# A change to a kernel

A Trainium2 kernel in raw Bass. Each change is traced through the code before it is run; then its result is given, and at the end why.

## The inputs

From the reference program:

~~~python
D_MODEL = 1024
BATCH = 1
SEQ = 4096
DEPTH = 1
CHUNK = 64
HEAD_DIM = 64
A_HEADS = 8
A_LEFT_CHUNKS = 8
A_BAND = (A_LEFT_CHUNKS + 1) * CHUNK
REL_CLIP = 128
B_HEADS = 8
B_KV_HEADS = 2
WINDOW = 128
B_LEFT_CHUNKS = WINDOW // CHUNK - 1
ROPE_THETA = 500000.0
ROT_DIM = HEAD_DIM // 4
D_A = A_HEADS * HEAD_DIM
D_B = B_HEADS * HEAD_DIM
D_BKV = B_KV_HEADS * HEAD_DIM
D_MIX = D_A + D_B
IN_SPLITS = (D_A, D_A, D_A, D_A, D_B, D_BKV, D_BKV, D_B)
D_IN = sum(IN_SPLITS)
PLE_DIM = 256
DN_ALPHA = (2 * DEPTH) ** 0.25
DN_BETA = (8 * DEPTH) ** -0.25
LN_EPS = 1e-5
kernel_name = "hybrid_chunked_relbias_swa_sink_deepnorm"
_drawn_inputs = setup_inputs
def setup_inputs(seed: int = 0) -> dict:
    key = jax.random.key(seed)
    ks = jax.random.split(key, 12)
    f32 = jnp.float32
    x = jax.random.normal(ks[0], (BATCH, SEQ, D_MODEL), f32)
    p = jax.random.normal(ks[1], (DEPTH, BATCH, SEQ, PLE_DIM), f32)
    positions = jnp.broadcast_to(jnp.arange(SEQ, dtype=jnp.int32)[None, :], (BATCH, SEQ))
    col_scales = (1.0, 1.0, DN_BETA, 1.0, 1.0, 1.0, DN_BETA, 1.0)
    col_scale = jnp.concatenate([jnp.full((n,), sc, f32) for n, sc in zip(IN_SPLITS, col_scales)])
    w_in = jax.random.normal(ks[2], (DEPTH, D_MODEL, D_IN), f32) * (D_MODEL ** -0.5) * col_scale
    rel_bias = jax.random.normal(ks[3], (DEPTH, A_HEADS, 2 * REL_CLIP + 1), f32) * 0.1
    sinks = jax.random.normal(ks[4], (DEPTH, B_HEADS), f32) * 0.5
    w_out = jax.random.normal(ks[5], (DEPTH, D_MIX, D_MODEL), f32) * (D_MIX ** -0.5) * DN_BETA
    ln_g = 1.0 + 0.02 * jax.random.normal(ks[6], (DEPTH, D_MODEL), f32)
    ln_b = 0.02 * jax.random.normal(ks[7], (DEPTH, D_MODEL), f32)
    w_ple_proj = jax.random.normal(ks[8], (DEPTH, PLE_DIM, D_MODEL), f32) * (PLE_DIM ** -0.5)
    w_ple_gate = jax.random.normal(ks[9], (DEPTH, D_MODEL, D_MODEL), f32) * (D_MODEL ** -0.5)
    return {"x": x, "p": p, "positions": positions, "w_in": w_in, "rel_bias": rel_bias,
            "sinks": sinks, "w_out": w_out, "ln_g": ln_g, "ln_b": ln_b,
            "w_ple_proj": w_ple_proj, "w_ple_gate": w_ple_gate}
def setup_inputs(seed=0):
    import zlib
    import numpy as np
    out = dict(_drawn_inputs(seed))
    spreads = {}
    factors = {'rel_bias': 22.336, 'sinks': 31.967, 'w_out': 2.887, 'ln_g': 7.508, 'ln_b': 7.858}
    for name, (base, spread) in spreads.items():
        noise = np.random.default_rng([zlib.crc32(name.encode()), seed]).standard_normal(out[name].shape)
        drawn = base * np.exp(spread * noise) if base else spread * noise
        out[name] = __import__('jax').numpy.asarray(drawn.astype(out[name].dtype))
    for name, factor in factors.items():
        out[name] = (out[name] * factor).astype(out[name].dtype)
    return out
~~~

## The kernel

This version passes the check below. Parts that the changes do not touch are left out, as marked.

~~~python
import numpy as np
import concourse.bass as bass
from concourse import mybir
from contextlib import ExitStack
D_MODEL, SEQ, CHUNK, HEAD = 1024, 4096, 64, 64
A_HEADS, A_LEFT, REL_CLIP = 8, 8, 128
B_HEADS, B_KV = 8, 2
THETA, ROT = 500000.0, 16
PLE = 256
LN_EPS = 1e-5
ALPHA = 2.0 ** 0.25
SCALE = HEAD ** -0.5
# ... lines 13 to 26 left out
NT = SEQ // P
# ... lines 28 to 31 left out
PART = NT // PARTS
# ... lines 33 to 35 left out
A_TURN = 2 * NT
# ... lines 37 to 53 left out
def a_unit(turn, i, lag):
    v = i - lag
    if v >= A_TURN or (v < 0 and isinstance(turn, int) and turn == 0):
        return None
    return A_TURN * turn + v, v % A_TURN // NT, v % NT
def build(nc, xT, x, pT, pos, w_in, rel_rev, sinks, w_out, w_gate, w_ple, ln_g, ln_b, rope_const, out):
# ... lines 60 to 62 left out
    with ctx:
        def sem(name):
            return ctx.enter_context(nc.semaphore(name))
# ... lines 66 to 99 left out
        av = sb("av", [P, 2, NT, P], f32r)
# ... lines 101 to 131 left out
        lng, lnb = (sb(n, [P, D_MODEL]) for n in ("lng", "lnb"))
        h = sb("h", [P, 3, D_MODEL])
        stage.close()
        setup = sem("setup")
        ident_ready = sem("ident_ready")
        consts_loaded = sem("consts_loaded")
        setup_stored = sem("setup_stored")
        setup_step = sem("setup_step")
        bias_stored = sem("bias_stored")
        p_over, b_over = sem("p_over"), sem("b_over")
        x_loaded = [sem(f"x_loaded{i}") for i in range(X_RING)]
        x_hi_done, x_split = sem("x_hi_done"), sem("x_split")
        w_loaded = sem("w_loaded")
        w_hi_done, w_split = sem("w_hi_done"), sem("w_split")
        acc_done, acc_free = sem("acc_done"), sem("acc_free")
        unit_act = sem("unit_act")
        unit_stored = [sem(f"unit_stored{i}") for i in range(2)]
        bq_stored = [sem(f"bq_stored{i}") for i in range(2)]
        rope_row, rope_step, rope_done = sem("rope_row"), sem("rope_step"), sem("rope_done")
        trig_loaded = [sem(f"trig_loaded{i}") for i in range(2)]
        first_loaded = [sem(f"first_loaded{i}") for i in range(PARTS)]
        job_loaded = [sem(f"job_loaded{i}") for i in range(2)]
        scores_done, scores_used = sem("scores_done"), sem("scores_used")
        shift_ready, exp_done, recip_ready = sem("shift_ready"), sem("exp_done"), sem("recip_ready")
        normed = [sem(f"normed{i}") for i in range(2)]
        probsT_done, probsT_hi, probsT_split = sem("probsT_done"), sem("probsT_hi"), sem("probsT_split")
        values_done, y_low_ready, y_summed = sem("values_done"), sem("y_low_ready"), sem("y_summed")
        y_gated = sem("y_gated")
        gate_loaded = [sem(f"gate_loaded{i}") for i in range(QSLOTS)]
        y_stored = [sem(f"y_stored{i}") for i in range(QSLOTS)]
        bq_loaded = [sem(f"bq_loaded{i}") for i in range(JB)]
        bk_loaded, bv_loaded = ([sem(f"{n}_loaded{i}") for i in range(2)] for n in ("bk", "bv"))
        bscores_done, bmax_done, bshift_ready = sem("bscores_done"), sem("bmax_done"), sem("bshift_ready")
        bexp_done, bden_step, bnormed = sem("bexp_done"), sem("bden_step"), sem("bnormed")
        bprobsT_done, bprobsT_hi, bprobsT_split = sem("bprobsT_done"), sem("bprobsT_hi"), sem("bprobsT_split")
        bv_done = sem("bv_done")
        bv_ready = sem("bv_ready")
        bvalues_done, by_low_ready, by_summed = sem("bvalues_done"), sem("by_low_ready"), sem("by_summed")
        by_gated = sem("by_gated")
        bgate_loaded = [sem(f"bgate_loaded{i}") for i in range(2)]
        by_stored = [sem(f"by_stored{i}") for i in range(2)]
        cw_loaded = [sem(f"cw_loaded{i}") for i in range(STRIPS)]
        cw_hi_done, cw_split = sem("cw_hi_done"), sem("cw_split")
        ln_loaded = sem("ln_loaded")
        y_loaded, p_loaded = ([sem(f"{n}_loaded{i}") for i in range(2)] for n in ("y", "p"))
        xn_loaded = sem("xn_loaded")
        y_hi_done, y_split = sem("y_hi_done"), sem("y_split")
        p_hi_done, p_split = sem("p_hi_done"), sem("p_split")
        mix_done, h_done = sem("mix_done"), sem("h_done")
        hT_done, hT_hi_done, hT_split = sem("hT_done"), sem("hT_hi_done"), sem("hT_split")
        ple_done, gate_done, sig_done = sem("ple_done"), sem("gate_done"), sem("sig_done")
# ... lines 183 to 188 stand in the diff
            return range(2 * r, 2 * r + 2) if units == 4 and r < 2 else range(r, r + 1) if units == 8 and r < 4 else ()
        def x_after(r):
            return range(2 * (r - 1), 2 * r + (2 if r == 7 else 0)) if r > 0 else ()
        def wait_head(eng, turn, s, t):
            if isinstance(turn, int) and turn == 0 and s == 0:
                if t % PART == 0:
                    eng.wait_ge(first_loaded[t // PART], 16 * (9 if t == 0 else 7))
            elif t == 0:
                eng.wait_ge(job_loaded[s], 144 * (turn + s))
        block = ctx.enter_context(nc.Block())
        @block.sync
        def _(sp):
            for sm in (*unit_stored, *bq_stored, *y_stored, *by_stored, *out_stored):
                sp.sem_inc(sm, 16)
            def load_panel(col, width):
                sp.dma_start(w_raw[:, :, 0:width],
                             w_in[:, bass.ds(col, width)].rearrange("(k p) n -> p k n", p=P)).then_inc(w_loaded, 16)
            load_panel(COL_QK, PW)
            def store_unit(unit, slot, dst, n=2):
                sp.wait_ge(acc_free, unit + 9)
                src = stage_out[:, slot, 0:n, :]
                if n == 1:
                    src = stage_out[:, slot, 0, :]
                sp.dma_start(dst, src).then_inc(unit_stored[slot], 16)
            def load_x_piece(half, c):
                j, kp = c // 4, c % 4
                sp.wait_ge(x_split, half * X_CHUNKS + max(c - X_RING + 1, 0) + 2)
                sp.dma_start(x_raw[:, c % X_RING, :, :],
                             xT[2 * kp * P:2 * kp * P + 2 * P, half * HALF + j * TB:half * HALF + j * TB + TB]
                             .rearrange("(k p) t -> p k t", p=P)).then_inc(x_loaded[c % X_RING], 16)
            def load_bias(head, s, done):
                for r0, n in ((0, 192), (64, 256)):
                    sp.dma_start(bias[r0:r0 + 64, s, NBW - 256:NBW - 256 + n],
                                 bias_q_d[bass.ds(head * P + r0, 64), 0:n]).then_inc(done, 16)
            def load_job(head, s, piece, done, t0=0, t1=NT):
                cols = slice(t0 * P, t1 * P)
                if piece < 4:
                    dst, c, r0 = ((aq_hi, 0, 0), (aq_hi, 0, HEAD), (aq_lo, 1, 0), (aq_lo, 1, HEAD))[piece]
                    sp.dma_start(dst[r0:r0 + HEAD, s, cols].bitcast(f32), qk_d[c, bass.ds(head * HEAD, HEAD), cols]
                                 ).then_inc(done, 16)
                elif piece < 6:
                    c = piece - 4
                    sp.dma_start(ak[c * HEAD:c * HEAD + HEAD, s, cols].bitcast(f32),
                                 qk_d[c, bass.ds(D_A + head * HEAD, HEAD), cols]).then_inc(done, 16)
                else:
                    sp.dma_start(av[:, s, t0:t1, :].bitcast(f32),
                                 v_d[cols, bass.ds(head, 1), :, :].rearrange("(t p) h c d -> p t (h c d)", p=P)
                                 ).then_inc(done, 16)
            def first_head(part):
                for piece in range(7):
                    load_job(0, 0, piece, first_loaded[part], part * PART, (part + 1) * PART)
# ... lines 240 to 350 left out
            def stage_a(it, load_next):
                for s in range(2):
                    quad0 = 16 * it + 8 * s
                    head = 2 * it + s
                    more = load_next or s == 0
                    for q in range(QUADS):
# ... lines 357 to 361 left out
                        elif more:
                            load_gate(head + 1, q + QSLOTS - QUADS)
                        if q == 0 and more:
                            load_job(head + 1, 1 - s, 4, job_loaded[1 - s])
                            load_job(head + 1, 1 - s, 5, job_loaded[1 - s])
                        if q == 1 and more:
                            load_job(head + 1, 1 - s, 6, job_loaded[1 - s])
                        if q == QUADS - 2 and load_next:
                            sp.wait_ge(scores_used, A_TURN * it + NT * s + NT + 1)
# ... lines 371 to 376 left out
                        if not more:
# ... lines 378 to 383 left out
                            if q == QUADS - 2:
                                sp.wait_ge(scores_used, A_HEADS * NT + 1)
# ... lines 386 to 408 left out
                sp.wait_ge(by_gated, u + 1)
                sp.dma_start(g_b[:, u % 2, :, :], gated_rows(g_d, u)).then_inc(bgate_loaded[u % 2], 16)
            load_bgate(0)
            load_bk(0, 1)
            load_bv(0, 1)
            strips = ([w_out[k * P:k * P + P, :] for k in range(KT)] + [w_gate[k * P:k * P + P, :] for k in range(KT)]
                      + [w_ple[k * P:k * P + P, :] for k in range(2)])
            def load_strip(n):
                sp.dma_start(strip[:, n % STRIPS, :], strips[n]).then_inc(cw_loaded[n % STRIPS], 16)
            def load_tile(t, s):
                sp.dma_start(y_raw[:, s, :, :], y_d[:, bass.ds(t * P, P)].rearrange("(k p) t -> p k t", p=P)
                             ).then_inc(y_loaded[s], 16)
                sp.dma_start(p_raw[:, s, :, :], pT[:, bass.ds(t * P, P)].rearrange("(k p) t -> p k t", p=P)
                             ).then_inc(p_loaded[s], 16)
            def load_x(t):
                sp.dma_start(x_nat[:, :], x[bass.ds(t * P, P), :]).then_inc(xn_loaded, 16)
            def more_strips(n0, count):
                for n in range(n0, n0 + count):
                    sp.wait_ge(cw_split, n - STRIPS + 1)
                    load_strip(n)
            GROUP = 2 * B_UNITS
            strip_steps = [step for step in range(5 * B_ALL // 8, B_ALL) if step % 4 in (1, 2)][:STRIPS]
            for step in range(B_ALL + B_DRAIN - 1):
                group, since = step // GROUP, step % GROUP
                if step % 4 == 3 and group + 1 < 4:
                    sp.wait_ge(bscores_done, step + 1)
                    load_bq(group + 1, since // 4, 0)
                if step % 4 == 0 and 0 < step < 3 * GROUP + 1:
                    load_bq((step - 1) // GROUP + 1, (step - 1) % GROUP // 4, 1)
                if group in (1, 2) and since in (1, 2):
                    load_bk(1, group - 1, (since - 1,))
                if group in (1, 2) and since == 5:
                    sp.wait_ge(bv_done, B_UNITS * group)
                    load_bv(1, group - 1)
                if step in strip_steps:
                    load_strip(strip_steps.index(step))
                u = step - B_DRAIN + 1
                if u == B_ALL - 3:
                    sp.wait_ge(bvalues_done, B_ALL)
                    for stored in by_stored:
                        sp.wait_ge(stored, 16 * (3 * GROUP // 2 + 1))
                    load_tile(0, 0)
                if u == B_ALL - 2:
                    more_strips(STRIPS + DRAIN_LOADS, 2)
                if u >= 0:
                    if u + 1 < B_ALL:
                        load_bgate(u + 1)
                    sp.wait_ge(by_gated, u + 3)
                    sp.dma_start(gated_rows(y_d, u), y_b[:, u % 2, :, :, :].rearrange("p h c q -> p h (c q)")
                                 ).then_inc(by_stored[u % 2], 16)
# ... lines 459 to 466 stand in the diff
            load_tile(1, 1)
            more_strips(STRIPS + DRAIN_LOADS + 3, len(strips) - STRIPS - DRAIN_LOADS - 3)
            sp.wait_ge(by_stored[0], 16 * 33)
            sp.wait_ge(by_stored[1], 16 * 33)
            sp.sem_inc(b_over, 1)
            sp.wait_ge(cw_split, len(strips))
# ... lines 473 to 491 stand in the diff
        def _(pool):
            pool.memset(ident[:, :], 0.0).then_inc(setup_step, 1)
            pool.wait_ge(setup_step, 1)
            pool.affine_select(out=ident[:, :], in_=ident[:, :], compare_op=ALU.not_equal, fill=1.0, base=0,
                               pattern=[[-1, P]], channel_multiplier=1).then_inc(ident_ready, 1)
            pool.dma_start(rope_c[:, :], rope_const).then_inc(consts_loaded, 16)
            for g in range(SEQ // TB):
                pool.dma_start(work[ROT * g:ROT * g + ROT, 0, :].bitcast(i32),
                               bass.AP(tensor=pos.tensor, offset=TB * g, ap=[[0, ROT], [1, TB]])
                               ).then_inc(consts_loaded, 16)
            pool.dma_start(bias_row[:, 127:384], rel_rev).then_inc(consts_loaded, 16)
            for hd in range(2):
                pool.dma_start(sink_sb[64 * hd:64 * hd + 64, 0, :],
                               bass.AP(tensor=sinks.tensor, offset=4 * hd, ap=[[0, 64], [1, 4]]),
                               ).then_inc(consts_loaded, 16)
            pool.wait_ge(setup, 3)
            for g in range(8):
                for c in range(2):
                    pool.dma_start(trig_d[c, :, TB * g:TB * g + TB], swap[16 * g:16 * g + 16, c, :]
                                   ).then_inc(setup_stored, 16)
            pool.dma_start(bias_d[:, 0:384], bias_row[:, :]).then_inc(setup_stored, 16)
            pool.wait_ge(setup_stored, 16 * 17)
            pool.dma_start(bias_q_d.rearrange("(h q) c -> h q c", q=P),
                           bass.AP(tensor=bias_d.tensor, offset=127, ap=[[384, A_HEADS], [-1, P], [1, 256]])
                           ).then_inc(bias_stored, 16)
            pool.memset(credit[:, 1:2], 0.0).then_inc(by_gated, 2)
            with pool.Fori(0, QUADS * A_HEADS // QSLOTS) as it:
                for s in range(QSLOTS):
                    pool.wait_ge(y_summed, 2 * QSLOTS * it + 2 * s + 4)
                    pool.wait_ge(gate_loaded[s], 16 * it + 16)
                    pool.tensor_tensor(y_a[:, s, :], y_a[:, s, :], g_a[:, s, :], ALU.mult).then_inc(y_gated, 1)
            with pool.Fori(0, 32) as it:
                for s in range(2):
                    pool.wait_ge(by_summed, 2 * it + s + 4)
                    pool.wait_ge(bgate_loaded[s], 16 * it + 16)
                    yb = y_b[:, s, :, :, :].rearrange("p h c q -> p (h c q)")
                    pool.tensor_tensor(yb, yb, g_b[:, s, :, :].rearrange("p h t -> p (h t)"),
                                       ALU.mult).then_inc(by_gated, 1)
            pool.wait_ge(ln_loaded, 32)
            def scale_shift(t, slot):
                pool.wait_ge(normalized, t + 1)
                pool.tensor_tensor(h[:, slot, :], h[:, slot, :], lng[:, :], ALU.mult).then_inc(scaled, 1)
                pool.wait_ge(scaled, t + 1)
                pool.tensor_tensor(h[:, slot, :], h[:, slot, :], lnb[:, :], ALU.add).then_inc(shifted, 1)
            with pool.Fori(0, 10) as it:
# ... lines 537 to 543 stand in the diff
            def split_w(panel, i, slot, width=PW):
                if i == 0:
                    act.wait_ge(w_loaded, 16 * (panel + 1))
                act.activation(w_hi[:, slot, 2 * i:2 * i + 2, 0:width], w_raw[:, 2 * i:2 * i + 2, 0:width],
                               ACT.Copy).then_inc(w_hi_done, 1)
            def split_x(half, c):
                slot = c % X_RING
                in_half = len(range(slot, X_CHUNKS, X_RING))
                act.wait_ge(x_loaded[slot], 16 * (half * in_half + c // X_RING + 1))
                act.activation(x_hi[:, 2 * (c % 4):2 * (c % 4) + 2, (c // 4) * TB:(c // 4) * TB + TB],
                               x_raw[:, slot, :, :], ACT.Copy).then_inc(x_hi_done, 1)
            for i in range(4):
                split_w(0, i, 0)
            for half in range(2):
                base = half * UNITS
                pbase = half * PANELS
                if half == 0:
                    for c in range(X_CHUNKS):
                        split_x(0, c)
                    act.wait_ge(setup, 1)
                    act.activation(swap[:, 1, :], work[:, 1, :], ACT.Sin)
                    act.activation(swap[:, 0, :], work[:, 1, :], ACT.Sin, scale=0.5).then_inc(setup, 1)
                def before(unit, slot):
                    act.wait_ge(acc_done, unit + 1)
                    act.wait_ge(unit_stored[slot], 8 * unit - 8 * slot + 16)
                def split_unit(unit, r):
                    before(unit, r % 2)
                    act.activation(stage_out[:, r % 2, 0, :].bitcast(f32r), psum[:, r % 8, :],
                                   ACT.Copy).then_inc(unit_act, 1)
                def panel(w, slot, units, next_width, unit_fn, last=False):
                    for r in range(units):
                        unit_fn(r)
                        for i in split_after(r, units):
                            if not last or half == 0:
                                split_w(pbase + w + 1, i, 1 - slot, next_width)
                        if last and half == 0:
                            for c in x_after(r):
                                split_x(1, c)
                with act.Fori(0, 2) as it:
                    for s in range(2):
                        def fn(r):
                            split_unit(base + 16 * it + 8 * s + r, r)
                        panel(2 * it + s, s, 8, PW, fn)
                with act.Fori(0, 2) as it:
                    for s in range(2):
                        def fn(r):
                            unit = base + 32 + 16 * it + 8 * s + r
                            act.wait_ge(acc_done, unit + 1)
                            act.wait_ge(acc_free, unit + 7)
                            act.activation(work[:, r % 2, :], psum[:, r % 8, :], ACT.Sigmoid).then_inc(unit_act, 1)
                        panel(4 + 2 * it + s, s, 8, PW, fn)
# ... lines 595 to 644 left out
                unit = a_unit(it, i, 3)
                if unit and unit[2] % 8 not in VECTOR_NORMS:
                    u, s, t = unit
                    n, r = min(BAND, t + 1), t % RING
                    act.wait_ge(recip_ready, u + 1)
                    act.activation(prob[:, r, NBW - n * P:NBW], prob[:, r, NBW - n * P:NBW], ACT.Copy,
                                   scale=a_col(A_RECIP, r)).then_inc(normed[0], 1)
            for i in range(A_TURN):
                a_step(0, i)
            with act.Fori(1, A_HEADS // 2) as it:
                for i in range(A_TURN):
                    a_step(it, i)
            for i in range(A_TURN, A_TURN + A_DRAIN):
                a_step(A_HEADS // 2 - 1, i)
            def b_step(step):
                u = step - 1
                if 0 <= u < B_ALL:
                    act.wait_ge(bshift_ready, u + 1)
                    pair, s, i = b_unit(u)
                    q = u % 4
                    for c in range(4):
                        lo = CHUNK if s == 0 and i == 0 and c == 0 else 0
                        act.activation(prob_b[:, q, c, lo:P], psum[:, u % 2, c * P + lo:c * P + P], ACT.Exp,
                                       bias=small[:, 16 + 4 * q + c:17 + 4 * q + c], scale=SCALE,
                                       accum_out=small[:, 32 + 4 * q + c:33 + 4 * q + c])
                    act.activation(small[:, 48 + 4 * q:52 + 4 * q], small[:, 16 + 4 * q:20 + 4 * q], ACT.Exp,
                                   bias=sink_sb[:, 0, pair:pair + 1], scale=1.0).then_inc(bexp_done, 1)
                u = step - 4
                if 0 <= u < B_ALL:
                    act.wait_ge(bprobsT_done, u + 1)
                    act.activation(ptb_hi[:, u % 4, :, :].rearrange("p c q -> p (c q)"), psum[:, 2 + u % 2, :],
                                   ACT.Copy).then_inc(bprobsT_hi, 1)
                u = step - 4
                if 0 <= u < B_ALL and u % 2 == 0:
                    act.wait_ge(bv_done, u // 2 + 1)
                    act.activation(v_b[:, u // 2 % 4, :, :].rearrange("p c d -> p (c d)"), psum[:, 7, :],
                                   ACT.Copy).then_inc(bv_ready, 1)
                u = step - 7
                if 0 <= u < B_ALL:
                    act.wait_ge(bvalues_done, u + 1)
                    act.wait_ge(by_summed, u + 2)
                    act.activation(yb_low[:, u % 2, :], psum[HEAD:P, 4 + u % 3, :], ACT.Copy).then_inc(by_low_ready, 1)
            strips = ([(wo_hi, k) for k in range(KT)] + [(wg_hi, k) for k in range(KT)] + [(wp_hi, k) for k in range(2)])
            def strip_hi(n):
                dst, k = strips[n]
                act.wait_ge(cw_loaded[n % STRIPS], 16 * (n // STRIPS + 1))
                if n == KT:
                    act.wait_ge(bv_done, B_ALL // 2)
                act.activation(dst[:, k, :], strip[:, n % STRIPS, :], ACT.Copy).then_inc(cw_hi_done, 1)
            for step in range(B_ALL + B_DRAIN):
# ... lines 695 to 708 stand in the diff
                act.wait_ge(hT_done, t + 1)
                act.activation(hT_hi[:, :, :].rearrange("p k t -> p (k t)"),
                               psum[:, 2:4, :].rearrange("p a b -> p (a b)"), ACT.Copy).then_inc(hT_hi_done, 1)
            def sigmoid(t):
                act.wait_ge(gate_done, t + 1)
                act.wait_ge(h2_done, t + 1)
                act.activation(sg[:, :], psum[:, 4:6, :].rearrange("p a b -> p (a b)"), ACT.Sigmoid).then_inc(sig_done, 1)
# ... lines 716 to 730 stand in the diff
                    t = 2 * it + s
                    y_tile_hi(t + 2, s)
                    p_tile_hi(t + 2, s)
                    sigmoid(t)
                    hT_tile_hi(t + 1)
                    root(t)
            sigmoid(30)
            hT_tile_hi(31)
            root(30)
            sigmoid(31)
            root(31)
        @block.vector
        def _(dve):
            dve.memset(credit[:, 2:3], 0.0).then_inc(acc_free, 8)
            dve.memset(credit[:, 3:4], 0.0).then_inc(x_split, 2)
            dve.memset(credit[:, 4:5], 0.0).then_inc(probsT_split, 2)
            dve.memset(credit[:, 5:6], 0.0).then_inc(y_summed, 2)
            dve.memset(credit[:, 6:7], 0.0).then_inc(by_summed, 3)
            for sm in (rope_done, scores_used, h2_done, ple_gated):
                dve.sem_inc(sm, 1)
            dve.memset(trig[:, :, 0, :], 1.0).then_inc(rope_step, 1)
            dve.memset(trig[:, :, 1, :], 0.0).then_inc(rope_step, 1)
            SET0 = 2
            def split_w(panel, i, slot, width=PW):
                dve.wait_ge(w_hi_done, 4 * panel + i + 1)
                dve.tensor_tensor(w_lo[:, slot, 2 * i:2 * i + 2, 0:width], w_raw[:, 2 * i:2 * i + 2, 0:width],
                                  w_hi[:, slot, 2 * i:2 * i + 2, 0:width].bitcast(f32), ALU.subtract).then_inc(w_split, 1)
            step = [0]
            def chain(ins):
                step[0] += 1
                ins.then_inc(ln_step, 1)
                dve.wait_ge(ln_step, step[0])
            def tables():
                dve.wait_ge(consts_loaded, 16 * 12)
                chain(dve.tensor_copy(bias_row[:, 0:127], bias_row[:, 127:128].to_broadcast([A_HEADS, 127])))
                chain(dve.tensor_copy(small[0:A_HEADS, 0:1], bias_row[:, 127:128]))
                chain(dve.tensor_scalar(bias_row[:, :], bias_row[:, :], small[0:A_HEADS, 0:1], 1.0 / SCALE,
                                        ALU.subtract, ALU.mult))
                chain(dve.tensor_scalar(sink_sb[:, 1, :], sink_sb[:, 0, :], -1.0, None, ALU.mult))
                C1, C2 = 6.28125, 0.0019350051879882812
                C3 = 2 * np.pi - C1 - C2
                ang, kk, prod = work[:, 1, :], swap[:, 0, :], swap[:, 1, :]
                chain(dve.tensor_copy(kk, work[:, 0, :].bitcast(i32)))
                chain(dve.tensor_scalar(ang, kk, rope_c[:, 0:1], None, ALU.mult))
                ROUND = 12582912.0
                chain(dve.tensor_scalar(kk, ang, 1.0 / (2 * np.pi), None, ALU.mult))
                chain(dve.tensor_scalar(kk, kk, ROUND, None, ALU.add))
                chain(dve.tensor_scalar(kk, kk, ROUND, None, ALU.subtract))
                for c in (C1, C2, float(C3)):
                    chain(dve.tensor_scalar(prod, kk, c, None, ALU.mult))
# ... lines 781 to 784 left out
                chain(dve.tensor_tensor(swap[:, 0, :], swap[:, 0, :], swap[:, 0, :], ALU.mult))
                chain(dve.tensor_scalar(swap[:, 0, :], swap[:, 0, :], -2.0, 1.0, ALU.mult, ALU.add))
                dve.tensor_scalar(swap[:, 1, :], swap[:, 1, :], rope_c[:, 1:2], None, ALU.mult).then_inc(setup, 1)
# ... lines 788 to 794 left out
            for half in range(2):
# ... lines 796 to 820 left out
                with dve.Fori(0, 2) as it:
                    for s in range(2):
                        def fn(r):
# ... lines 824 to 826 left out
                            dve.tensor_tensor(stage_out[:, r % 2, 0, :], psum[:, r % 8, :], work[:, r % 2, :],
                                              ALU.mult).then_inc(acc_free, 1)
                        panel(4 + 2 * it + s, s, 8, PW, fn)
                def rope_unit(unit, rope, j, tl, slot):
# ... lines 831 to 833 left out
                    dve.tensor_tensor(swap[:, 1, :], row, trig[:, j % 2, 0, :], ALU.mult).then_inc(rope_step, 1)
# ... lines 835 to 837 left out
                    dve.tensor_tensor(swap[:, 0, :], swap[:, 0, :], trig[:, j % 2, 1, :], ALU.mult).then_inc(rope_step, 1)
                    dve.wait_ge(rope_step, SET0 + 3 * rope + 3)
                    dve.tensor_tensor(row, swap[:, 0, :], swap[:, 1, :], ALU.add).then_inc(rope_done, 1)
# ... lines 841 to 865 left out
            def a_step(it, i):
# ... lines 867 to 876 left out
                if unit:
# ... lines 878 to 883 left out
                    dve.tensor_tensor_reduce(
# ... lines 885 to 887 left out
                        scale=1.0, scalar=-3e38, op0=ALU.add, op1=ALU.max,
# ... lines 889 to 895 left out
                if unit:
                    u, s, t = unit
                    dve.wait_ge(scores_used, u + 2)
                    dve.tensor_scalar(a_col(A_SHIFT, t % RING), a_col(A_MAX, t % RING), -SCALE, None,
                                      ALU.mult).then_inc(shift_ready, 1)
                unit = a_unit(it, i, 3)
                if unit and unit[2] % 8 in VECTOR_NORMS:
# ... lines 903 to 905 left out
                    dve.tensor_scalar(prob[:, r, NBW - n * P:NBW], prob[:, r, NBW - n * P:NBW],
                                      a_col(A_RECIP, r), None, ALU.mult).then_inc(normed[1], 1)
                unit = a_unit(it, i, A_DRAIN - 1)
                if unit and unit[2] % 2 == 1:
# ... lines 910 to 912 left out
                    if isinstance(it, int) and it == 0 and t == 1:
# ... lines 914 to 918 left out
                    dve.tensor_tensor(y_a[:, (pr // 2) % QSLOTS, (pr % 2) * 2 * P:(pr % 2 + 1) * 2 * P],
                                      psum[0:HEAD, 6 + pr % 2, 0:2 * P], y_low[:, pr % 2, :], ALU.add).then_inc(y_summed, 1)
# ... lines 921 to 931 left out
            def b_step(step):
# ... lines 933 to 954 left out
                if 0 <= u < B_ALL:
                    dve.wait_ge(bexp_done, u + 1)
                    dve.tensor_tensor(den, den, small[:, 48 + 4 * (u % 4):52 + 4 * (u % 4)], ALU.add).then_inc(bden_step, 1)
                u = step
                if u < B_ALL:
                    dve.wait_ge(bmax_done, u + 1)
                    dve.tensor_scalar(small[:, 16 + 4 * (u % 4):20 + 4 * (u % 4)], small[:, 4 * (u % 4):4 * (u % 4) + 4],
                                      -SCALE, sink_sb[:, 1, pair:pair + 1], ALU.mult, ALU.min).then_inc(bshift_ready, 1)
# ... lines 963 to 967 left out
                if 0 <= u < B_ALL:
                    dve.wait_ge(by_low_ready, u + 1)
                    dve.wait_ge(by_stored[u % 2], 16 * (u // 2 + 1))
                    dve.tensor_tensor(y_b[:, u % 2, :, :, :].rearrange("p h c q -> p c h q"),
                                      psum[0:HEAD, 4 + u % 3, :].rearrange("p (c h q) -> p c h q", c=4, h=2),
                                      yb_low[:, u % 2, :].rearrange("p (c h q) -> p c h q", c=4, h=2),
                                      ALU.add).then_inc(by_summed, 1)
                u = step - 2
                if 0 <= u < B_ALL:
                    dve.wait_ge(bden_step, BDEN0 + 2 * u + 2)
                    dve.tensor_tensor(prob_b[:, u % 4, :, :], prob_b[:, u % 4, :, :],
                                      den.unsqueeze(2).to_broadcast([P, 4, P]), ALU.mult).then_inc(bnormed, 1)
# ... lines 980 to 1000 left out
            def residual(t, slot, stored):
# ... lines 1002 to 1005 left out
                dve.scalar_tensor_tensor(h[:, slot, :], x_nat[:, :], ALPHA32,
                                         psum[:, 0:2, :].rearrange("p a b -> p (a b)"), ALU.mult, ALU.add
                                         ).then_inc(h_done, 1)
# ... lines 1009 to 1014 left out
            def layer_norm(t, slot):
                hs = h[:, slot, :]
                dve.wait_ge(ple_done, t + 1)
                dve.wait_ge(sig_done, t + 2)
                dve.tensor_tensor(sg[:, :], sg[:, :], psum[:, 6:8, :].rearrange("p a b -> p (a b)"),
                                  ALU.mult).then_inc(ple_gated, 1)
                dve.wait_ge(ple_gated, t + 2)
                dve.tensor_tensor(hs, hs, sg[:, :], ALU.add).then_inc(h2_done, 1)
                dve.wait_ge(h2_done, t + 2)
                dve.bn_stats(small[:, 0:6], hs[:, 0:512]).then_inc(ln_step, 1)
                dve.bn_stats(small[:, 6:12], hs[:, 512:1024]).then_inc(ln_step, 1)
                dve.wait_ge(ln_step, LN0 + LN_STEPS * t + 2)
                dve.memset(credit[:, 7:8], 0.0)
                dve.bn_aggr(small[:, 12:14], small[:, 0:12]).then_inc(ln_step, 1)
                dve.wait_ge(ln_step, LN0 + LN_STEPS * t + 3)
                var, inv, root, tmp = (small[:, c:c + 1] for c in (13, 14, 15, 16))
                dve.tensor_scalar(var, var, LN_EPS, None, ALU.add).then_inc(ln_step, 1)
                dve.wait_ge(ln_step, LN0 + LN_STEPS * t + 4)
                dve.reciprocal(inv, var).then_inc(inverse_done, 1)
                dve.wait_ge(root_done, t + 1)
                dve.tensor_tensor(tmp, root, root, ALU.mult).then_inc(ln_step, 1)
                dve.wait_ge(ln_step, LN0 + LN_STEPS * t + 5)
                dve.tensor_tensor(tmp, tmp, var, ALU.mult).then_inc(ln_step, 1)
                dve.wait_ge(ln_step, LN0 + LN_STEPS * t + 6)
                dve.tensor_scalar(tmp, tmp, -0.5, 1.5, ALU.mult, ALU.add).then_inc(ln_step, 1)
                dve.wait_ge(ln_step, LN0 + LN_STEPS * t + 7)
                dve.tensor_tensor(tmp, tmp, root, ALU.mult).then_inc(ln_step, 1)
                dve.wait_ge(ln_step, LN0 + LN_STEPS * t + 8)
                dve.tensor_scalar(hs, hs, small[:, 12:13], tmp, ALU.subtract, ALU.mult).then_inc(normalized, 1)
            dve.wait_ge(by_summed, B_ALL + 3)
            y_tile_lo(0, 0)
            for n in range(DRAIN_STRIPS, 14):
                strip_lo(n)
            dve.wait_ge(cw_split, 14)
            residual(0, 0, None)
            y_tile_lo(1, 1)
            for n in range(14, len(strips)):
                strip_lo(n)
            p_tile_lo(0, 0)
            p_tile_lo(1, 1)
            dve.wait_ge(cw_split, len(strips))
            hT_tile_lo(0)
            def c_step(t, i, s, stored):
                y_tile_lo(t + 2, s)
                p_tile_lo(t + 2, s)
                residual(t + 1, (i + 1) % 3, stored)
                hT_tile_lo(t + 1)
                layer_norm(t, i % 3)
            with dve.Fori(0, 5) as it:
                for i in range(6):
                    c_step(6 * it + i, i, i % 2, 16 * (2 * it + (i + 1) // 3))
            residual(31, 1, 16 * 10)
# ... lines 1067 to 1072 stand in the diff
                return pe.matmul(dst, lhs, rhs, start=start, stop=stop)
            for half in range(2):
                base = half * UNITS
                pbase = half * PANELS
                def unit(number, bank, slot, c, j):
                    pe.wait_ge(acc_free, number + 1)
                    for k in range(KT):
                        wh, wl = (w[:, slot, k, c * P:c * P + P] for w in (w_hi, w_lo))
                        xh, xl = (t[:, k, j * TB:j * TB + TB] for t in (x_hi, x_lo))
                        mm(psum[:, bank, :], wh, xh, k == 0, False)
                        mm(psum[:, bank, :], wh, xl, False, False)
                        last = mm(psum[:, bank, :], wl, xh, False, k == KT - 1)
                    last.then_inc(acc_done, 1)
                with pe.Fori(0, 5) as it:
                    for s in range(2):
                        pe.wait_ge(w_split, 4 * (pbase + 2 * it + s + 1))
                        for r in range(8):
                            if s == 0 and r % 2 == 0:
                                pe.wait_ge(x_split, 16 * half + 4 * (r // 2 + 1) + 2)
                            unit(base + 16 * it + 8 * s + r, r, s, r % 2, r // 2)
                for w in range(2):
                    pe.wait_ge(w_split, 4 * (pbase + 11 + w))
                    for r in range(4):
                        unit(base + 80 + 4 * w + r, 4 * w + r, w, 0, r)
                for w in range(2):
                    pe.wait_ge(w_split, 4 * (pbase + 13 + w))
                    for r in range(8):
                        pe.wait_ge(acc_free, base + 88 + 8 * w + r + 1)
                        for tt in range(2):
                            tok = (2 * r + tt) * P
                            dst = psum[:, r, tt * PW:tt * PW + PW]
                            for k in range(KT):
                                xh, xl = (t[:, k, tok:tok + P] for t in (x_hi, x_lo))
                                wh, wl = (t[:, w, k, :] for t in (w_hi, w_lo))
                                mm(dst, xh, wh, k == 0, False)
                                mm(dst, xh, wl, False, False)
                                last = mm(dst, xl, wh, False, k == KT - 1)
                        last.then_inc(acc_done, 1)
            pe.wait_ge(ident_ready, 1)
            def a_scores(u, s, t):
                n = min(BAND, t + 1)
                w = n * P // 2
                k0 = (t + 1 - n) * P
                pe.wait_ge(scores_used, u + 1)
                for q in (aq_hi, aq_lo):
                    for a in range(2):
                        last = mm(psum[:, a, 0:w], q[:, s, t * P:t * P + P], ak[:, s, k0 + a * w:k0 + a * w + w],
                                  q is aq_hi, q is aq_lo)
                last.then_inc(scores_done, 1)
            def a_transpose(u, t, done, count):
                n = min(BAND, t + 1)
                e = t % 2
                pe.wait_ge(done, count)
# ... lines 1126 to 1228 left out
            def mix(t, split0=None):
                pe.wait_ge(y_split, t + 1)
                if split0 is None:
                    pe.wait_ge(h_done, t)
# ... lines 1233 to 1241 left out
            def transpose_h(t, slot):
                pe.wait_ge(h_done, t + 1)
# ... lines 1244 to 1300 left out
~~~

## The check

Each version is built for the chip and then run in the instruction-level simulator with its race detector on. The run must end, and the outputs must be finite and agree with the reference within bounds. A version can fail by a data race, a semaphore race, a deadlock, NaN or inf, wrong values, a read of memory that it has not written, or a refusal by the build. The simulator fills memory that was never written with NaN and refuses most reads of bytes that still belong to an earlier tile.

## Change 1, to the kernel above

~~~diff
--- before.py
+++ after.py
@@ -183,6 +183,7 @@
         ple_gated, h2_done = sem("ple_gated"), sem("h2_done")
         ln_step, normalized, scaled = sem("ln_step"), sem("normalized"), sem("scaled")
         shifted = sem("shifted")
+        last_scaled, last_shifted = sem("last_scaled"), sem("last_shifted")
         inverse_done, root_done = sem("inverse_done"), sem("root_done")
         out_stored = [sem(f"out_stored{i}") for i in range(3)]
         def split_after(r, units):
@@ -459,8 +460,8 @@
                 n = step - B_ALL + STRIPS
                 if STRIPS <= n < STRIPS + DRAIN_LOADS:
                     more_strips(n, 1)
-            def store_out(t, slot):
-                sp.wait_ge(shifted, t + 1)
+            def store_out(t, slot, done=None):
+                sp.wait_ge(done or shifted, 1 if done else t + 1)
                 sp.dma_start(out[bass.ds(t * P, P), :], h[:, slot, :]).then_inc(out_stored[slot], 16)
             load_x(0)
             more_strips(STRIPS + DRAIN_LOADS + 2, 1)
@@ -473,19 +474,18 @@
             for dst, src in ((lng, ln_g), (lnb, ln_b)):
                 sp.dma_start(dst[:, :], bass.AP(tensor=src.tensor, offset=0, ap=[[0, P], [1, D_MODEL]])
                              ).then_inc(ln_loaded, 16)
-            def stage_c(t, i, more):
-                if more > 1:
+            def stage_c(t, i, more=True):
+                if more:
                     sp.wait_ge(p_split, t + 1)
                     load_tile(t + 2, i % 2)
-                if more > 0:
-                    sp.wait_ge(h_done, t + 1)
-                    load_x(t + 1)
+                sp.wait_ge(h_done, t + 1)
+                load_x(t + 1)
                 store_out(t, i % 3)
             with sp.Fori(0, 5) as it:
                 for i in range(6):
-                    stage_c(6 * it + i, i, 2)
-            stage_c(30, 0, 1)
-            stage_c(31, 1, 0)
+                    stage_c(6 * it + i, i)
+            stage_c(30, 0, False)
+            store_out(31, 1, last_shifted)
             for slot, count in ((0, 11), (1, 11), (2, 10)):
                 sp.wait_ge(out_stored[slot], 16 * count + 16)
         @block.gpsimd
@@ -537,7 +537,6 @@
                 for i in range(3):
                     scale_shift(3 * it + i, i)
             scale_shift(30, 0)
-            scale_shift(31, 1)
         @block.scalar
         def _(act):
             act.sem_inc(sig_done, 1)
@@ -695,14 +694,14 @@
                 b_step(step)
                 if B_ALL <= step < B_ALL + DRAIN_STRIPS:
                     strip_hi(step - B_ALL)
-            def y_tile_hi(t, s):
-                act.wait_ge(y_loaded[s], 16 * (t // 2 + 1) if isinstance(t, int) else 8 * (t - s) + 16)
-                if not isinstance(t, int) or t > 0:
+            def y_tile_hi(t, s, first=False):
+                act.wait_ge(y_loaded[s], 8 * (t - s) + 16)
+                if not first:
                     act.wait_ge(mix_done, t)
                 act.activation(y_hi[:, :, :], y_raw[:, s, :, :], ACT.Copy).then_inc(y_hi_done, 1)
-            def p_tile_hi(t, s):
-                act.wait_ge(p_loaded[s], 16 * (t // 2 + 1) if isinstance(t, int) else 8 * (t - s) + 16)
-                if not isinstance(t, int):
+            def p_tile_hi(t, s, first=False):
+                act.wait_ge(p_loaded[s], 8 * (t - s) + 16)
+                if not first:
                     act.wait_ge(ple_done, t - 1)
                 act.activation(p_hi[:, s, :, :], p_raw[:, s, :, :], ACT.Copy).then_inc(p_hi_done, 1)
             def hT_tile_hi(t):
@@ -716,15 +715,15 @@
             def root(t):
                 act.wait_ge(inverse_done, t + 1)
                 act.activation(small[:, 15:16], small[:, 14:15], ACT.Sqrt).then_inc(root_done, 1)
-            y_tile_hi(0, 0)
+            y_tile_hi(0, 0, True)
             for n in range(DRAIN_STRIPS, 14):
                 strip_hi(n)
             y_tile_hi(1, 1)
             for n in range(14, len(strips)):
                 strip_hi(n)
             act.wait_ge(b_over, 1)
-            p_tile_hi(0, 0)
-            p_tile_hi(1, 1)
+            p_tile_hi(0, 0, True)
+            p_tile_hi(1, 1, True)
             hT_tile_hi(0)
             with act.Fori(0, 15) as it:
                 for s in range(2):
@@ -1067,6 +1066,11 @@
             hT_tile_lo(31)
             layer_norm(30, 0)
             layer_norm(31, 1)
+            dve.wait_ge(ln_loaded, 32)
+            dve.wait_ge(normalized, NT)
+            dve.tensor_tensor(h[:, 1, :], h[:, 1, :], lng[:, :], ALU.mult).then_inc(last_scaled, 1)
+            dve.wait_ge(last_scaled, 1)
+            dve.tensor_tensor(h[:, 1, :], h[:, 1, :], lnb[:, :], ALU.add).then_inc(last_shifted, 1)
         @block.tensor
         def _(pe):
             def mm(dst, lhs, rhs, start, stop):
~~~

### Trace

1. The hunks in order.
   - Semaphores: adds `last_scaled` and `last_shifted`.
   - SP `store_out`: gains `done=None`, which changes the semaphore and the value it waits for.
   - SP `stage_c`: `more` becomes a boolean. The h_done wait and `load_x` become unconditional, and tile 31 is stored by a direct `store_out(31, 1, last_shifted)`.
   - Pool: removes `scale_shift(31, 1)`.
   - ACT `y_tile_hi` and `p_tile_hi`: one formula for the load wait, with a `first` flag in place of the isinstance tests. The four opening calls are edited.
   - DVE: after `layer_norm(31, 1)`, two waits, a multiply by `lng`, a wait, and an add of `lnb`, all on `h[:, 1, :]`.

2. Do the new semaphores still fit? The Trainium skill's overview gives 256 hardware semaphores per NeuronCore. Counting the printed `sem(...)` calls, without the lists sized by X_RING, PARTS, QSLOTS, JB and STRIPS, gives 95 before and 97 after. Those sizes are in omitted lines. Each is a ring or part count of a kernel that already built, so an exact total cannot be formed. Growth is two. No printed line points to a shortage.

3. SP `store_out` inside the loop is called as `store_out(t, i % 3)`, so `done` is None. `done or shifted` gives `shifted`, and the value is `t + 1`, as before. For tile 31, `done` is a semaphore handle, used for its truth. An ordinary object is true, so the wait is `last_shifted >= 1`. If the handle counted as false, SP would wait for `shifted >= 32`, which now never comes. Nothing printed gives the handle a truth value of its own, so this branch is only a residual risk.

4. SP `stage_c` by hand:
   - t=0: old `more`=2 ran p_split>=1, load_tile(2,0), h_done>=1, load_x(1), store slot 0. New `more=True` runs the same five.
   - t=29 (it=4, i=5): load_tile(31,1), load_x(30), store slot 2, as before.
   - t=30: old `more`=1 skipped load_tile and ran h_done>=31, load_x(31), store slot 0. New `False` does exactly that.
   - t=31: old `more`=0 only stored. New code only stores, from slot 1, and 31%3=1.
   - The closing waits: slot 0 holds tiles 0..30 by three, 11 stores. Slot 1 holds 1..31, 11 stores. Slot 2 holds 10. With the initial 16 these reach 192, 192 and 176, which is what `16 * count + 16` asks.

5. Pool now runs 10 trips of 3, tiles 0 to 29, then tile 30. Its last increments are `scaled`=31 and `shifted`=31. Does any wait still need 32? The printed waits on `shifted` are in `store_out`, whose largest value is now 31 (t=30). The printed waits on `scaled` are in `scale_shift`, also 31. The waits removed with the call are normalized>=32 and scaled>=32; the DVE code replaces them with its own waits.

6. ACT `y_tile_hi`. Tile 0: 8*(0-0)+16=16, where the old form gave 16*(0//2+1)=16. Tile 1, s=1: 8*0+16=16, old 16*(0+1)=16. In the loop, `y_tile_hi(t + 2, s)` at it=0, s=0 is tile 2 with 32; at it=14, s=1 it is tile 31 with 8*30+16=256, the 16th load of slot 1. The old symbolic form is the same expression. The mix_done wait: tile 0 passes `True` and skips it; tile 1 omits the flag and waits `mix_done >= 1`, as the old `t > 0` did.

7. ACT `p_tile_hi`. Old code skipped the ple_done wait for every integer t, so for tiles 0 and 1. Would a lost flag on tile 1 matter? `p_tile_hi(1, 1, True)` carries it, so that one also skips. In the loop `first` is False and the wait is `ple_done >= t - 1`, as before. The other printed calls are the two in the loop.

8. DVE, first new waits. `ln_loaded >= 32`: SP issues two loads, 16 each, total 32, and no other printed increment exists, so only both complete loads satisfy it. Could DVE wait there while SP waits for DVE? SP issues these loads after `cw_split, len(strips)`, which DVE feeds through `strip_lo` long before `layer_norm(31, 1)`, and before SP's stage_c loop. No cycle.

9. `normalized >= NT`. NT = 4096/128 = 32. `normalized` has no initial credit: DVE's sem_inc list is rope_done, scores_used, h2_done, ple_gated. Layer_norm increments it once per tile, so 32 means tile 31's final `tensor_scalar` on h slot 1 completed. This wait is needed: the VectorE page says the drain does not make a same-engine read-after-write safe. The second pair is guarded likewise: the multiply increments last_scaled to 1, `dve.wait_ge(last_scaled, 1)`, then the add.

10. Who else touches h slot 1? Tile 28 was the previous user; residual(31, 1, 16 * 10) carries the store count for it, though its wait is in omitted lines that the change does not touch. Pool at that time may still be working on tile 30 in slot 0, disjoint bytes. `lng` and `lnb` are only read by both engines. PE's transpose of h tile 31 precedes layer_norm's own rewrite of that slot, through ple/gate results, so the later writes add no new reader conflict. SP reads slot 1 after last_shifted=1, which comes from the add itself on completion.

11. Operand legality. Each `tensor_tensor` is [128, 1024] fp32 in SBUF, both inputs starting at partition 0, so the different-quadrant rule is not met. The output coincides exactly with in0, and `tensor_tensor` has no 2-port mode, so the partial-overlap hazard is absent. Contention with Pool's SBUF reads only costs time.

12. Values: h*lng, then +lnb, the same order and dtype as Pool's version. The VectorE page gives fp32 compute, so agreement within bounds is expected.

13. Weighing: no step leaves a fault. The riskiest new access is DVE's multiply reading h slot 1 right after layer_norm wrote it, closed by `dve.wait_ge(normalized, NT)`; next is SP's store, closed by `last_shifted`. The forecast is that the version passes, with a small residue for the truth test on a semaphore handle and for omitted lines.

Verdict before the run: it passes the check (chance of passing: 95 in 100).

### Result

The version passed the check.

## Why change 1 passed

A near version failed with a semaphore race:

~~~text
SemaphoreRace: DVE (I-9677) increments semaphore 218:scaled from 31 to 32 and is not ordered after Pool (I-2177)'s wait for it >= 31, which can be met by Pool (I-2175) (incremented it to 31) and also by this update: on hardware the wait may pass after either.
~~~

From that version to this one:

~~~diff
--- before.py
+++ after.py
@@ -184,4 +184,5 @@
         ln_step, normalized, scaled = sem("ln_step"), sem("normalized"), sem("scaled")
         shifted = sem("shifted")
+        last_scaled, last_shifted = sem("last_scaled"), sem("last_shifted")
         inverse_done, root_done = sem("inverse_done"), sem("root_done")
         out_stored = [sem(f"out_stored{i}") for i in range(3)]
@@ -460,6 +461,6 @@
                 if STRIPS <= n < STRIPS + DRAIN_LOADS:
                     more_strips(n, 1)
-            def store_out(t, slot):
-                sp.wait_ge(shifted, t + 1)
+            def store_out(t, slot, done=None):
+                sp.wait_ge(done or shifted, 1 if done else t + 1)
                 sp.dma_start(out[bass.ds(t * P, P), :], h[:, slot, :]).then_inc(out_stored[slot], 16)
             load_x(0)
@@ -474,17 +475,16 @@
                 sp.dma_start(dst[:, :], bass.AP(tensor=src.tensor, offset=0, ap=[[0, P], [1, D_MODEL]])
                              ).then_inc(ln_loaded, 16)
-            def stage_c(t, i, more):
-                if more > 1:
+            def stage_c(t, i, more=True):
+                if more:
                     sp.wait_ge(p_split, t + 1)
                     load_tile(t + 2, i % 2)
-                if more > 0:
-                    sp.wait_ge(h_done, t + 1)
-                    load_x(t + 1)
+                sp.wait_ge(h_done, t + 1)
+                load_x(t + 1)
                 store_out(t, i % 3)
             with sp.Fori(0, 5) as it:
                 for i in range(6):
-                    stage_c(6 * it + i, i, 2)
-            stage_c(30, 0, 1)
-            stage_c(31, 1, 0)
+                    stage_c(6 * it + i, i)
+            stage_c(30, 0, False)
+            store_out(31, 1, last_shifted)
             for slot, count in ((0, 11), (1, 11), (2, 10)):
                 sp.wait_ge(out_stored[slot], 16 * count + 16)
@@ -1069,7 +1069,7 @@
             dve.wait_ge(ln_loaded, 32)
             dve.wait_ge(normalized, NT)
-            dve.tensor_tensor(h[:, 1, :], h[:, 1, :], lng[:, :], ALU.mult).then_inc(scaled, 1)
-            dve.wait_ge(scaled, NT)
-            dve.tensor_tensor(h[:, 1, :], h[:, 1, :], lnb[:, :], ALU.add).then_inc(shifted, 1)
+            dve.tensor_tensor(h[:, 1, :], h[:, 1, :], lng[:, :], ALU.mult).then_inc(last_scaled, 1)
+            dve.wait_ge(last_scaled, 1)
+            dve.tensor_tensor(h[:, 1, :], h[:, 1, :], lnb[:, :], ALU.add).then_inc(last_shifted, 1)
         @block.tensor
         def _(pe):
~~~

The easiest place to break is the count shared between two engines. DVE now scales tile 31 while Pool may still be scaling tile 30. The added waits, `ln_loaded` at 32 and `normalized` at NT = 32, order DVE after the loads and its own layer norm. They do not order it after Pool's work on tile 30.

In this version Pool alone increments `scaled` and `shifted`, to 31 each. DVE's two added instructions increment only `last_scaled` and `last_shifted`, to 1 each. The deciding lines are `.then_inc(last_scaled, 1)`, `dve.wait_ge(last_scaled, 1)` and `.then_inc(last_shifted, 1)`, with SP storing through `store_out(31, 1, last_shifted)`.

The near version had `.then_inc(scaled, 1)` on DVE. Its message says I-9677's increment from 31 to 32 is not ordered after Pool I-2177's wait for 31, which Pool's I-2175 or DVE's update can meet. That wait is likely the one in `scale_shift(30, 0)`. If DVE's update came first, Pool's add could start before its own multiply finished (not run). The rule behind the message: an update that could meet a wait meant for another must be ordered after that wait, or after the increments that the wait counts.

The near version's `.then_inc(shifted, 1)` likely had the same fault against SP's wait for 31. The message does not name it.

On a chip. No chip run of this version is shown, and a pass in the simulator leaves that open.

The trace in hindsight. Steps 5, 9 and 10 together carry the forecast: Pool stops at 31, DVE has its own pair, and Pool may still be on tile 30. The trace never asked why new names were needed, so the race through a shared `scaled` was missed though all its parts were on the page. One step has a false statement: step 1 says that the four opening calls are edited, but the diff edits three, and `y_tile_hi(1, 1)` stands unchanged, as step 6 reads it. The forecast does not rest on it. The recounts give 95 and 97 semaphores, 192, 192 and 176 for the stores, and 256 for tile 31's load wait. The result settles, for the build and simulator, the open doubts of steps 2 and 3: the semaphores fit, and `done or shifted` picks the handle. Step 10's `residual` wait and PE ordering rested partly on left-out lines.

To carry over. When the last item of a loop moves to another engine, check whether its increments share a semaphore with the old engine's, and whether anything orders them after the waits for lower counts or after the increments that those waits count; a separate semaphore removes that question.
